# A change to a kernel

A Trainium2 kernel in Tile. Each change is traced through the code before it is run; then its result is given, and at the end why.

## The inputs

From the reference program:

~~~python
D_MODEL = 1024
BATCH = 1
SEQ = 512
DEPTH = 1
DEC_BATCH = 1
DEC_SEQ = 1024
PAST_LEN = 128
HEAD_DIM = 128
A_Q_HEADS = 8
A_KV_HEADS = 2
A_HALF_WINDOW = 128
A_BLOCK = 128
B_GROUPS = ((128, 1), (512, 4), (2048, 16))
B_HEADS = 4
B_BLOCK = 64
D_FF = 4 * D_MODEL
ROPE_THETA = 10000.0
EPS = 1e-6
NEG = -1e30
A_Q = A_Q_HEADS * HEAD_DIM
A_KV = A_KV_HEADS * HEAD_DIM
B_W = B_HEADS * HEAD_DIM
N_B = len(B_GROUPS)
D_IN = A_Q + 2 * A_KV + 3 * N_B * B_W + 2 * D_MODEL
kernel_name = "hybrid_window_dilated_encoder"
_drawn_inputs = setup_inputs
def setup_inputs(seed: int = 0) -> dict:
    key = jax.random.key(seed)
    ks = jax.random.split(key, 14)
    f32 = jnp.float32
    def nrm(k, shape, scale):
        return jax.random.normal(k, shape, f32) * scale
    return {
        "x_prompt": nrm(ks[0], (BATCH, SEQ, D_MODEL), 1.0),
        "x_sample": nrm(ks[1], (DEC_BATCH, DEC_SEQ, D_MODEL), 1.0),
        "w_in": nrm(ks[2], (DEPTH, D_MODEL, D_IN), D_MODEL ** -0.5),
        "sink": nrm(ks[3], (DEPTH, A_Q_HEADS), 0.5),
        "w_a": nrm(ks[4], (DEPTH, A_Q, D_MODEL), A_Q ** -0.5),
        "w_b": nrm(ks[5], (DEPTH, B_W, D_MODEL), B_W ** -0.5),
        "w_o": nrm(ks[6], (DEPTH, D_MODEL, D_MODEL), D_MODEL ** -0.5),
        "g_pre_mix": 1.0 + nrm(ks[7], (DEPTH, D_MODEL), 0.1),
        "g_post_mix": 1.0 + nrm(ks[8], (DEPTH, D_MODEL), 0.1),
        "g_pre_mlp": 1.0 + nrm(ks[9], (DEPTH, D_MODEL), 0.1),
        "g_post_mlp": 1.0 + nrm(ks[10], (DEPTH, D_MODEL), 0.1),
        "w_1": nrm(ks[11], (DEPTH, D_MODEL, D_FF), D_MODEL ** -0.5),
        "w_2": nrm(ks[12], (DEPTH, D_FF, D_MODEL), D_FF ** -0.5),
    }
def setup_inputs(seed=0):
    import zlib
    import numpy as np
    out = dict(_drawn_inputs(seed))
    spreads = {}
    factors = {'sink': 8.0}
    for name, (base, spread) in spreads.items():
        noise = np.random.default_rng([zlib.crc32(name.encode()), seed]).standard_normal(out[name].shape)
        drawn = base * np.exp(spread * noise) if base else spread * noise
        out[name] = __import__('jax').numpy.asarray(drawn.astype(out[name].dtype))
    for name, factor in factors.items():
        out[name] = (out[name] * factor).astype(out[name].dtype)
    return out
~~~

## The kernel

This version passes the check below. Parts that the changes do not touch are left out, as marked.

~~~python
from contextlib import ExitStack
import numpy as np
import concourse.bass as bass
import concourse.tile as tile
from concourse import mybir
from concourse._compat import with_exitstack
F32 = mybir.dt.float32
F32R = mybir.dt.float32r
BF16 = mybir.dt.bfloat16
AF = mybir.ActivationFunctionType
ALU = mybir.AluOpType
PSUM = bass.MemoryType.PSUM
DRAM = bass.MemoryType.DRAM
D = 1024
HD = 128
P = 128
KT = D // P
DFF = 4096
# ... lines 19 to 22 left out
SEQS = (512, 1024)
BIG = 3.0e38
T = sum(SEQS)
OFF = (0, SEQS[0])
NT = T // 512
NR = T // P
def _table():
    half, L = HD // 2, max(SEQS)
    inv = np.power(np.float64(10000.0), -np.arange(half, dtype=np.float64) / half).astype(np.float32)
    ang = (np.arange(L, dtype=np.float32)[None, :] * inv[:, None]).astype(np.float32).astype(np.float64)
# ... lines 33 to 42 left out
    out += [band(p, p, 64), same(4)]
    return np.concatenate(out, 1).astype(np.float32)
M_A, M_1, M_2L, M_3L, M_2S, M_3S, M_END = np.cumsum([0, 384, 256, 384, 128, 128, 128]).tolist()
@with_exitstack
def encoder_kernel(ctx: ExitStack, tc: tile.TileContext, A: dict, outs: dict):
    nc = tc.nc
    w_in, w_a, w_b, w_o, w_1, w_2 = (A[k][0] for k in ("w_in", "w_a", "w_b", "w_o", "w_1", "w_2"))
    xs = [A[k][0].rearrange("(r p) d -> r p d", p=P) for k in ("x_prompt", "x_sample")]
    ys = [outs[k][0].rearrange("(r p) d -> r p d", p=P) for k in ("y_prompt", "y_sample")]
# ... lines 52 to 63 stand in the diff
    nc.sync.dma_start(ident, A["ident"])
    mhalf = fixed.tile([P, 1], F32, name="mhalf")
    nc.vector.memset(mhalf, -0.5)
    nsink = fixed.tile([P, AQ], F32, name="nsink")
    ones = fixed.tile([1, P], F32, name="ones")
    nc.vector.memset(ones, 1.0)
    def bcast(pool, src, n, name, **kw):
        t = pool.tile([P, n], F32, name=name, **kw)
        nc.sync.dma_start(t, bass.AP(tensor=src.tensor, offset=src.offset, ap=[[0, P], [1, n]]))
        return t
    def load_w(src, kt, cols):
        raw = wp.tile([P, kt, cols], F32, tag="raw", name="raw", bufs=2)
        wh = wp.tile([P, kt, cols], F32R, tag="wH", name="wH")
        wl = wp.tile([P, kt, cols], F32R, tag="wL", name="wL")
        nc.sync.dma_start(raw, src.rearrange("(k p) f -> p k f", p=P))
        nc.scalar.activation(wh, raw, AF.Copy)
        nc.gpsimd.tensor_sub(wl, raw, wh.bitcast(F32))
        return wh, wl
    def split(h, l, src):
        nc.scalar.activation(h, src, AF.Copy)
        nc.vector.tensor_sub(l, src, h.bitcast(F32))
    def mm3(out, sh, sl, mh, ml, first, last):
        nc.tensor.matmul(out, sh, mh, start=first, stop=False)
        nc.tensor.matmul(out, sh, ml, start=False, stop=False)
        nc.tensor.matmul(out, sl, mh, start=False, stop=last)
    def mm_tile():
        return ps.tile([P, 512], F32, tag="mm", name="mm")
    def rstd(st):
        nc.vector.tensor_scalar(st[:, 0:1], st[:, 0:1], 1.0 / D, EPS, op0=ALU.mult, op1=ALU.add)
        nc.gpsimd.tensor_tensor(st[:, 2:3], st[:, 0:1], mhalf, op=ALU.pow)
        return st[:, 2:3]
    def rms(pool, src, junk):
        st = pool.tile([P, 3], F32, tag="rs", name="rs", bufs=4)
        nc.scalar.activation(junk, src, AF.Square, accum_out=st[:, 0:1])
        return rstd(st)
    def to_T(pools, xn, hH, hL, cols):
        pts = [p.tile([P, 4, P], F32, tag=tag, name="pt", bufs=4 if tag == "py" else None) for p, tag in pools]
        for b, pt in enumerate(pts):
            for k in range(4):
                nc.tensor.transpose(pt[:, k, :], xn[:, (4 * b + k) * P:(4 * b + k + 1) * P], ident)
        for b, pt in enumerate(pts):
            split(hH[:, 4 * b:4 * b + 4, cols], hL[:, 4 * b:4 * b + 4, cols], pt)
    hpool = tc.alloc_tile_pool(name="hT", bufs=1, reuse_waits="tile")
    hH = hpool.tile([P, KT, T], F32R, name="hH")
    hL = hpool.tile([P, KT, T], F32R, name="hL")
    psb = tc.alloc_tile_pool(name="psb", bufs=2, space=PSUM, reuse_waits="tile")
    aw = tc.alloc_tile_pool(name="aw", bufs=2, side="right", reuse_waits="tile")
    ST = [aw.tile([P, BH, 2, 3, L // P], F32, name=f"ST{i}", bufs=1) for i, L in enumerate(SEQS)]
    ST1 = [aw.tile([P, BH, 2, L // P], F32, name=f"ST1{i}", bufs=1) for i, L in enumerate(SEQS)]
    tab = aw.tile([P, 2, max(SEQS)], F32, name="tab", bufs=1)
    mask = aw.tile([P, M_END], F32, name="mask", bufs=1)
    def qk_tile(which, si, dt):
        return aw.tile([P, 2, SEQS[si]], dt, tag=f"{which}{si}", name=f"{which}{si}", bufs=1)
    held = {}
    def qk_held(which, si, dt):
        if (which, si, dt) not in held:
            held[which, si, dt] = qk_tile(which, si, dt)
        return held[which, si, dt]
    loads, units, last_use, due = [], [], [], []
    def add_load(src, kt, cols):
        loads.append((src, kt, cols))
        last_use.append(None)
        return len(loads) - 1
    def add_unit(ls, fn):
        for n in ls:
            last_use[n] = len(units)
        units.append(fn)
    raws, ws = {}, {}
    def start_load(n):
        src, kt, cols = loads[n]
        raws[n] = wp.tile([P, kt, cols], F32, tag="raw", name="raw", bufs=2)
        nc.sync.dma_start(raws[n], src.rearrange("(k p) f -> p k f", p=P))
    def end_load(n):
        src, kt, cols = loads[n]
        raw = raws.pop(n)
        wh = wp.tile([P, kt, cols], F32R, tag="wH", name="wH")
        wl = wp.tile([P, kt, cols], F32R, tag="wL", name="wL")
        for kk in (slice(0, 2), slice(2, 4)) if n < 2 else (slice(0, kt),):
            nc.scalar.activation(wh[:, kk], raw[:, kk], AF.Copy)
            (nc.vector if n == 1 and kk.start else nc.gpsimd).tensor_sub(wl[:, kk], raw[:, kk], wh[:, kk].bitcast(F32))
        ws[n] = wh, wl
    later = []
    def z_units(n, t, done):
        tk = slice(t * 512, (t + 1) * 512)
        st = {}
        def unit(k):
            if k == 0:
                st["p"] = mm_tile()
            wh, wl = ws[n]
# ... lines 153 to 157 left out
    def rope_units(n, t, which, plane, folded, out):
        si = int(t * 512 >= OFF[1])
        L = SEQS[si]
        R, b = L // P, (t * 512 - OFF[si]) // 512
        tk = slice(b * 512, (b + 1) * 512)
        def done(p):
            whole = qk_held(which, si, F32R if plane is None else F32)
            o = out[si] = whole if plane is None else whole[:, plane]
            zs = aw.tile([P, 512], F32, tag="zs", name="zs")
            zc = aw.tile([P, 512], F32, tag="zc", name="zc", bufs=1)
            ov, cv, sv = zc if plane is None else o[:, tk], zc, zs
            if folded:
                ov = o.rearrange("k (r p) -> k p r", p=P)[:, b * 512 // R:(b + 1) * 512 // R]
                cv, sv = (v.rearrange("k (p r) -> k p r", r=R) for v in (zc, zs))
            later.append(lambda: nc.vector.tensor_mul(zc, p, tab[:, 0, tk]))
            later.append(lambda: nc.vector.tensor_mul(zs[0:64], p[64:128], tab[64:128, 1, tk]))
            later.append(lambda: nc.vector.tensor_mul(zs[64:128], p[0:64], tab[0:64, 1, tk]))
            later.append(lambda: nc.vector.tensor_add(ov, cv, sv))
            if plane is None:
                later.append(lambda: nc.scalar.activation(o[:, 0, tk], zc, AF.Copy))
                later.append(lambda: nc.vector.tensor_sub(o[:, 1, tk], zc, o[:, 0, tk].bitcast(F32)))
        z_units(n, t, done)
    def gate_units(F):
        n = add_load(w_in[:, GB + F * P:GB + (F + 1) * P], KT, P)
        for t in range(NT):
            def done(p, t=t):
                gt = aw.tile([P, 512], F32, tag="zs", name="gt")
                evac(gt, p)
                nc.sync.dma_start(g_dr[F * P:(F + 1) * P, t * 512:(t + 1) * 512], gt)
# ... lines 187 to 196 left out
    def v_units(ls, kind, out, part=None):
        size = lambda s: len(range(s.start, s.stop, s.step or 1))
        todo = [[(si, j, pk)] for si in range(2) for j, pk in enumerate(picks(kind, si))]
# ... lines 200 to 207 left out
        while i < len(joined):
            grp = [joined[i]]
            one = lambda g: len(g) == 1 and size(g[0][2]) == P
# ... lines 211 to 215 left out
    def v_pair(ls, grp, out):
        st = {}
        def unit(jj, q):
# ... lines 219 to 223 left out
            for k in (2 * q, 2 * q + 1):
                wh, wl = ws[ls[k // 4]]
                mm3(st["p"][:m, jj, :], hH[:, k, pk], hL[:, k, pk], wh[:, k % 4, :], wl[:, k % 4, :],
                    k == 0, k == KT - 1)
            if jj == len(grp) - 1 and q == 3:
# ... lines 229 to 232 left out
                if len(grp) == 2:
                    si, j, _ = grp[0][0]
                    nc.scalar.copy(out[si][:, j:j + 2, :], p)
                else:
                    lo = 0
# ... lines 238 to 245 left out
    def evac(out, src):
        ev[0] += 1
        if ev[0] % 2:
            nc.scalar.copy(out, src)
        else:
            nc.vector.tensor_copy(out, src)
    def q_of(t, i):
        return t[:, i * P:(i + 1) * P]
    class Block:
        def __init__(self, hd, si, i):
            self.hd, self.si, self.i = hd, si, i
        def scores(self):
            kind, kT, qT, v, vc, head = (self.hd[x] for x in ("kind", "kT", "qT", "v", "vc", "head"))
            si, i = self.si, self.i
            L = SEQS[si]
# ... lines 261 to 268 left out
                st = aw.tile([P, 3], F32, tag="st", name="st", bufs=4)
# ... lines 270 to 309 left out
        def turn(self):
            sizes = self.sizes
            pt = psb.tile([P, len(sizes), P], F32, tag="pt", name="pt")
            self.pT = pT = aw.tile([P, len(sizes), P], F32, tag="pT", name="pT")
            a = 0
            for b, z in enumerate(sizes):
                nc.tensor.transpose(pt[:z, b, :], self.s[:, a:a + z], ident)
                a += z
            b = 0
            while b < len(sizes):
                e = b + 1
                while e < len(sizes) and sizes[e] == sizes[b]:
                    e += 1
                evac(pT[:sizes[b], b:e], pt[:sizes[b], b:e])
                b = e
# ... lines 325 to 344 left out
        for si, L in enumerate(SEQS):
            n = L // P
            tp = psb.tile([8 * n, P], F32, tag="pt", name="tp")
# ... lines 348 to 368 left out
    GB = AQ * HD + 2 * AKV * HD + 9 * 512
# ... lines 370 to 377 left out
        heads.append(dict(kind=kind, kT=kT, qT={}, v=v, vc=vc, head=head, row=o_row))
# ... lines 379 to 471 left out
    xt, xh = {}, (slice(0, 512), slice(512, D))
    def start_row(r):
        xt[r] = qk_held("kq"[r // 2 % 2], 1, F32)[:, r % 2]
        for cc in xh if r == 0 else (slice(0, D),):
            nc.sync.dma_start(xt[r][:, cc], row(xs, r)[:, cc])
    def norm_row(r):
        x = xt[r]
        junk = aw.tile([P, D], BF16, tag="zs", name="junk")
        if r:
            rs = rms(aw, x, junk)
        else:
            st = aw.tile([P, 3], F32, tag="rs", name="rs", bufs=4)
# ... lines 484 to 488 left out
            rs = rstd(st)
        for cc in (slice(0, D),) if r else xh:
# ... lines 491 to 501 left out
    for cc in xh:
# ... lines 503 to 532 left out
    slot = 0
# ... lines 534 to 557 left out
    pe.__exit__(None, None, None)
    aw.release()
    def gate(F, pool, tag, bufs):
        wh, wl = load_w(w_in[:, GB + F * P:GB + (F + 1) * P], KT, P)
        for t in range(NT):
            gt = pool.tile([P, 512], F32, tag=tag, name="gt", bufs=bufs)
            p = mm_tile()
            tk = slice(t * 512, (t + 1) * 512)
            for k in range(KT):
                mm3(p, wh[:, k], wl[:, k], hH[:, k, tk], hL[:, k, tk], k == 0, k == KT - 1)
            evac(gt, p)
            nc.sync.dma_start(g_dr[F * P:(F + 1) * P, t * 512:(t + 1) * 512], gt)
            yield
    mg = tc.alloc_tile_pool(name="mg", bufs=1, reuse_waits="tile")
    def merge(h, t):
        tk = slice(t * 512, (t + 1) * 512)
        si = int(t * 512 >= OFF[1])
        og = mg.tile([P, 3, 512], F32, tag="og", name="og")
        nc.sync.dma_start(og, o_dr.rearrange("(g p) f -> g p f", p=P)[AQ + h::BH, :, tk].rearrange("g p f -> p g f"))
        fb = mg.tile([P, 3, 512], F32, tag="fb", name="fb")
        src = f_dr[si][h, :, t * 512 - OFF[si]:(t + 1) * 512 - OFF[si]]
        nc.sync.dma_start(fb, bass.AP(tensor=src.tensor, offset=src.offset, ap=[[0, P]] + list(src.ap)))
# ... lines 580 to 582 left out
        nc.sync.dma_start(o_dr[(AQ + h) * P:(AQ + h + 1) * P, tk], og[:, 0])
    units = [(h, t) for t in range(NT) for h in range(BH)]
    for F in range(7, 16):
        for i, _ in enumerate(gate(F, mg, "gt", 2)):
            if units and (F + i) % 2:
                merge(*units.pop(0))
    mg.release()
    m1 = tc.alloc_tile_pool(name="m1", bufs=2, side="right", reuse_waits="tile")
    def load_o(j, t):
        oh = m1.tile([P, 512], F32R, tag="oH", name="oH", bufs=6)
        ol = m1.tile([P, 512], F32R, tag="oL", name="oL", bufs=6)
        raw = m1.tile([P, 512], F32, tag="ro", name="ro", bufs=3)
        nc.sync.dma_start(raw, o_dr[j * P:(j + 1) * P, t * 512:(t + 1) * 512])
        split(oh, ol, raw)
# ... lines 597 to 599 left out
    def sig(sg, b, F, t):
        nc.sync.dma_start(sg, g_dr[(b * KT + F) * P:(b * KT + F + 1) * P, t * 512:(t + 1) * 512])
        nc.scalar.activation(sg, sg, AF.Sigmoid)
        return sg
    hpool.release()
    psb.release()
    act = tc.alloc_tile_pool(name="act", bufs=3, reuse_waits="tile")
    pb = tc.alloc_tile_pool(name="pb", bufs=5, space=PSUM, reuse_waits="tile")
    def act_tile(dt=F32R):
        return (act.tile([P, KT, 512], dt, tag="aH", name="aH"), act.tile([P, KT, 512], dt, tag="aL", name="aL"))
    mT = []
    for t in range(NT):
        mH, mL = act_tile()
        mT.append((mH, mL))
        sa = [sg_tile(0) for _ in range(KT)]
        for br, (j0, j1), w in ((0, (0, AQ), w_a), (1, (AQ, AQ + BH), w_b)):
            acc = [mm_tile() if F < 3 else pb.tile([P, 512], F32, tag="m5", name="m5") for F in range(KT)]
            for j in range(j0, j1):
                wh, wl = load_w(w[(j - j0) * P:(j - j0 + 1) * P, :], 1, D)
                oh, ol = load_o(j, t)
                for F in range(KT):
                    fc = slice(F * P, (F + 1) * P)
                    mm3(acc[F], wh[:, 0, fc], wl[:, 0, fc], oh, ol, j == j0, j == j1 - 1)
            for F in range(KT):
                if br == 0:
                    sg = sig(sa[F], 0, F, t)
                    with tc.high_priority(400):
                        nc.vector.tensor_mul(sg, acc[F], sg)
                else:
                    sg = sig(sg_tile(1), 1, F, t)
                    with tc.high_priority(400):
                        nc.vector.tensor_mul(sg, acc[F], sg)
                    nc.vector.tensor_add(sa[F], sg, sa[F])
# ... lines 633 to 648 stand in the diff
            src, kt, cols = srcs[i]
            wraw[i] = wp.tile([P, kt, cols], F32, tag="raw", name="raw", bufs=2)
            nc.sync.dma_start(wraw[i], src.rearrange("(k p) f -> p k f", p=P))
    def w_split(i):
        if i < len(srcs):
            src, kt, cols = srcs[i]
            raw = wraw.pop(i)
            wh = wp.tile([P, kt, cols], F32R, tag="wH", name="wH")
            wl = wp.tile([P, kt, cols], F32R, tag="wL", name="wL")
            nc.scalar.activation(wh, raw, AF.Copy)
            nc.gpsimd.tensor_sub(wl, raw, wh.bitcast(F32))
            wsp[i] = wh, wl
    class Rows:
        def __init__(self, t):
            self.t = t
            self.sq = [yp.tile([P, 3], F32, tag="sq", name="sq", bufs=8) for _ in range(4)]
            self.yt = [yp.tile([P, D], F32, tag="yt", name="yt", bufs=4) for _ in range(4)]
            self.x, self.rs = {}, {}
        def squares(self, r, c, p, out=None):
            nc.scalar.activation(p if out is None else out, p, AF.Square, accum_out=self.sq[r][:, c:c + 1])
# ... lines 669 to 676 stand in the diff
                nc.gpsimd.tensor_add(st[:, 0:1], st[:, 0:1], st[:, 1:2])
            nc.gpsimd.tensor_scalar(st[:, 0:1], st[:, 0:1], 1.0 / D, EPS, op0=ALU.mult, op1=ALU.add)
            nc.gpsimd.tensor_tensor(st[:, 2:3], st[:, 0:1], mhalf, op=ALU.pow)
# ... lines 680 to 694 stand in the diff
            nc.scalar.activation(self.yt[r], self.x[r], AF.Square, accum_out=st[:, 0:1])
            return st
        def pre_factor(self, r, st):
            self.rs[r] = self.factor(st, False)
# ... lines 699 to 708 stand in the diff
    def py_tile(tag):
        if tag == "mm":
            return mm_tile()
        return pm.tile([P, 512], F32, tag=tag, name="py", bufs=4 if tag == "py" else 1)
    last = None
    mid = tc.manual_schedule()
    mid.__enter__()
    for i in range(3):
        w_start(i)
    w_split(0)
    w_split(1)
# ... lines 720 to 727 stand in the diff
        if last:
            for r in {0: (0, 1), 1: (2,), 2: (3,)}.get(spot, ()):
                last.first(r)
        w_split(i + 2)
        if last and spot < 4:
            last.second(spot)
        wh, wl = wsp.pop(i)
        mH, mL = mT[t]
        for r in (1, 2, 3, 0) if c and end else range(4):
            if kk == 0:
                py[c, r] = py_tile("py" if not c or (end and not r) else "mm" if r else "pt")
            rr = slice(r * P, (r + 1) * P)
            for k in range(2):
                K = 2 * kk + k
                mm3(py[c, r], mH[:, K, rr], mL[:, K, rr], wh[:, k], wl[:, k], K == 0, K == KT - 1)
        if last and 2 <= spot <= 5:
            last.turn(spot - 2, *(("mm", "mm") if spot < 4 else ("pt", "py") if end else ("py", "py")))
        for r in {3: (0, 1), 4: (2,), 5: (3,)}.get(spot, ()):
            cur.evac(r, 0, py[0, r])
        if spot == 7 and not end:
            for r in range(4):
                cur.load_x(r)
                cur.evac(r, 1, py[1, r])
# ... lines 751 to 918 stand in the diff
def kernel(**inputs):
    import concourse.bacc as _bacc
    from concourse.bass_utils import run_bass_kernel_spmd as _run
    nc = _bacc.Bacc("TRN2", target_bir_lowering=False, num_devices=1)
    given = {name: np.ascontiguousarray(inputs[name]) for name in _INS}
    given["ident"] = np.eye(P, dtype=np.float32)
    given["tab"] = _table()
    given["mask"] = _mask()
    arrays, args = {}, {}
    for name, a in given.items():
        arrays[f"in_{name}"] = a
        args[name] = nc.dram_tensor(f"in_{name}", a.shape, mybir.dt.from_np(a.dtype), kind="ExternalInput").ap()
    outs = {name: nc.dram_tensor(f"out_{name}", shape, F32, kind="ExternalOutput").ap() for name, shape in _OUTS}
# ... lines 932 to 934 left out
    return tuple(r.results[0][f"out_{name}"] for name, _ in _OUTS)
~~~

## The check

Each version is built for the chip and then run in the instruction-level simulator with its race detector on. The run must end, and the outputs must be finite and agree with the reference within bounds. A version can fail by a data race, a semaphore race, a deadlock, NaN or inf, wrong values, a read of memory that it has not written, or a refusal by the build. The simulator fills memory that was never written with NaN and refuses most reads of bytes that still belong to an earlier tile. Tile gives a tile its slot at its first write; tiles of one tag take their slots in the order in which the code first writes them, while other ready work may be reordered; a deadlock over slots is found when the kernel is built.

## Change 1, to the kernel above

~~~diff
--- before.py
+++ after.py
@@ -52,12 +52,14 @@
     R0 = SEQS[0] // P
     row = lambda v, r: v[0][r] if r < R0 else v[1][r - R0]
     fixed = ctx.enter_context(tc.tile_pool(name="fixed", bufs=1))
-    wp = ctx.enter_context(tc.tile_pool(name="wp", bufs=3))
+    wp = tc.alloc_tile_pool(name="wp", bufs=3)
     dram = ctx.enter_context(tc.tile_pool(name="dram", bufs=1, space=DRAM))
     ps = ctx.enter_context(tc.tile_pool(name="ps", bufs=3, space=PSUM))
     o_dr = dram.tile([(AQ + 3 * BH) * P, T], F32, name="o_dr")
     g_dr = dram.tile([2 * D, T], F32, name="g_dr")
     x2_dr = dram.tile([NR, P, D], F32, name="x2_dr")
+    h2_dr = dram.tile([NT, P, KT, 512], F32, name="h2_dr")
+    u_dr = dram.tile([DFF, T], F32, name="u_dr")
     f_dr = [dram.tile([BH, 3, L], F32, name=f"f_dr{i}") for i, L in enumerate(SEQS)]
     s_dr = [dram.tile([BH, 2, L], F32, name=f"s_dr{i}") for i, L in enumerate(SEQS)]
     ident = fixed.tile([P, P], F32, name="ident")
@@ -633,16 +635,12 @@
                     split(mH[:, F, :], mL[:, F, :], sa[F])
     pb.release()
     m1.release()
-    b4 = tc.alloc_tile_pool(name="b4", bufs=1, reuse_waits="tile")
     yp = tc.alloc_tile_pool(name="yp", bufs=1, side="right", reuse_waits="tile")
-    xp = tc.alloc_tile_pool(name="xp", bufs=2, reuse_waits="tile")
     pm = tc.alloc_tile_pool(name="pm", bufs=1, space=PSUM, reuse_waits="tile")
     gpm = bcast(yp, A["g_post_mix"], D, "gpm")
     g2 = bcast(yp, A["g_pre_mlp"], D, "g2")
-    h2 = [tuple(b4.tile([P, KT, 512], F32R, tag=k, name=k) for k in ("bH", "bL"))]
     steps = [(t, c, kk) for t in range(NT) for c in range(2) for kk in range(4)]
     srcs = [(w_o[kk * 256:(kk + 1) * 256, c * 512:(c + 1) * 512], 2, 512) for _, c, kk in steps]
-    srcs += [(w_1[:, 0:P], KT, P), (w_2[0:P, :], 1, D), (w_1[:, P:2 * P], KT, P)]
     wraw, wsp = {}, {}
     def w_start(i):
         if i < len(srcs):
@@ -669,8 +667,8 @@
         def evac(self, r, c, p):
             nc.scalar.copy(self.yt[r][:, c * 512:(c + 1) * 512], p)
             self.squares(r, c, p)
-        def load_x(self, r, at=None):
-            self.x[r] = (yp if r < 2 else xp).tile([P, D], F32, tag="xt", name="xt", bufs=2) if at is None else at
+        def load_x(self, r):
+            self.x[r] = yp.tile([P, D], F32, tag="xt", name="xt", bufs=4)
             nc.sync.dma_start(self.x[r], row(xs, 4 * self.t + r))
         def factor(self, st, both):
             if both:
@@ -680,15 +678,11 @@
             return st[:, 2:3]
         def post_factor(self, r):
             self.rs[r] = self.factor(self.sq[r], True)
-        def post(self, r, p=None):
+        def post(self, r):
             y = self.yt[r]
-            if p is None:
-                nc.vector.scalar_tensor_tensor(y, y, self.rs[r], gpm, op0=ALU.mult, op1=ALU.mult)
-            else:
-                for cc, src in ((slice(0, 512), y[:, 0:512]), (slice(512, D), p)):
-                    nc.vector.scalar_tensor_tensor(y[:, cc], src, self.rs[r], gpm[:, cc], op0=ALU.mult, op1=ALU.mult)
-        def add(self, r, eng):
-            eng.tensor_add(self.x[r], self.x[r], self.yt[r])
+            nc.vector.scalar_tensor_tensor(y, y, self.rs[r], gpm, op0=ALU.mult, op1=ALU.mult)
+        def add(self, r):
+            nc.vector.tensor_add(self.x[r], self.x[r], self.yt[r])
             nc.sync.dma_start(x2_dr[4 * self.t + r], self.x[r])
         def pre_squares(self, r):
             self.st = st = yp.tile([P, 3], F32, tag="rs", name="rs", bufs=4)
@@ -699,10 +693,16 @@
         def pre(self, r):
             nc.vector.scalar_tensor_tensor(self.yt[r], self.x.pop(r), self.rs[r], g2, op0=ALU.mult, op1=ALU.mult)
         def turn(self, r, *banks):
-            to_T([(ps if tag == "mm" else pm, tag) for tag in banks], self.yt[r], *h2[self.t], slice(r * P, (r + 1) * P))
+            hst = yp.tile([P, KT, P], F32, tag="hst", name="hst", bufs=2)
+            for b, tag in enumerate(banks):
+                pt = (ps if tag == "mm" else pm).tile([P, 4, P], F32, tag=tag, name="pt", bufs=4 if tag == "py" else None)
+                for k in range(4):
+                    nc.tensor.transpose(pt[:, k, :], self.yt[r][:, (4 * b + k) * P:(4 * b + k + 1) * P], ident)
+                evac(hst[:, 4 * b:4 * b + 4], pt)
+            nc.sync.dma_start(h2_dr[self.t][:, :, r * P:(r + 1) * P], hst)
         def first(self, r):
             self.post(r)
-            self.add(r, nc.vector)
+            self.add(r)
         def second(self, r):
             self.pre_factor(r, self.pre_squares(r))
             self.pre(r)
@@ -720,8 +720,6 @@
     for i, (t, c, kk) in enumerate(steps):
         end = t == NT - 1
         if (c, kk) == (0, 0):
-            if t:
-                h2.append(act_tile())
             cur, py = Rows(t), {}
         spot = 4 * c + kk
         w_start(i + 3)
@@ -751,168 +749,383 @@
                 cur.post_factor(r)
         if spot == 7:
             last = cur
-    xp.release()
-    ups = [tc.alloc_tile_pool(name="up", bufs=3, reuse_waits="tile")]
+    act.release()
+    wp.release()
     NC = DFF // P
-    un_ = [0]
-    def u_tile(w1, t, eng=nc.gpsimd, at=None, bank="mm"):
-        p = py_tile(bank)
-        for k in range(KT):
-            mm3(p, w1[0][:, k], w1[1][:, k], h2[t][0][:, k], h2[t][1][:, k], k == 0, k == KT - 1)
-        if at is None:
-            up = ups[un_[0] % 5 // 3]
-            un_[0] += 1
-            uh = up.tile([P, 512], F32R, tag="uH", name="uH")
-            ul = up.tile([P, 512], F32R, tag="uL", name="uL")
-        else:
-            uh, ul = at
-        v = ups[0].tile([P, 512], F32, tag="u", name="u", bufs=1)
-        nc.scalar.activation(v, p, AF.Relu)
-        if eng is nc.scalar:
-            eng.activation(v, v, AF.Square)
-        else:
-            eng.tensor_mul(v, v, v)
-        split(uh, ul, v)
-        return uh, ul
-    def mlp_row(r, us, w2s, early=False, first=False):
-        rr = slice(r % 4 * P, (r % 4 + 1) * P)
-        for half in range(2):
-            cc = slice(half * 512, (half + 1) * 512)
-            if not early:
-                p = pf.tile([P, 512], F32, tag="p2", name="p2")
+    HF = NC // 2
+    ws = tc.alloc_tile_pool(name="ws", bufs=1, reuse_waits="tile")
+    ma = tc.alloc_tile_pool(name="ma", bufs=1, reuse_waits="tile")
+    class Split:
+        def __init__(self):
+            self.at = {}
+        def get(self, name, k):
+            return self.at[name](k)
+    def hi_lo(pool, tag, shape, bufs):
+        return (pool.tile(shape, F32R, tag=f"{tag}H", name=f"{tag}H", bufs=bufs),
+                pool.tile(shape, F32R, tag=f"{tag}L", name=f"{tag}L", bufs=bufs))
+    def cut(dst, src, eng):
+        h, l = dst
+        nc.scalar.activation(h, src, AF.Copy)
+        eng.tensor_sub(l, src, h.bitcast(F32))
+    V, G = nc.vector, nc.gpsimd
+    def left(x, y, kt, ss, s4, out, tiles, eng, at):
+        a, b = slice(0, kt), slice(kt, 2 * kt)
+        def sums():
+            eng["S3"].tensor_sub(ss()[:, b], x()[:, a], y()[:, a])
+            eng["S1"].tensor_add(y()[:, a], y()[:, a], y()[:, b])
+            eng["S2"].tensor_sub(ss()[:, a], y()[:, a], x()[:, a])
+            eng["S4"].tensor_sub(s4(), x()[:, b], ss()[:, a])
+        def one(names, tag, src):
+            def go():
+                t = tiles(tag)
+                cut(t, src(), eng[names[0]])
+                for i, n in enumerate(names):
+                    out.at[n] = lambda k, i=i: (t[0][:, i * kt + k], t[1][:, i * kt + k])
+            return go
+        return [(at[0], sums), (at[1], one(("P1", "P2"), "wc", x)), (at[2], one(("P6", "P7"), "wc", ss)),
+                (at[3], one(("P5", "P4"), "wc", y)), (at[4], one(("P3",), "w4", s4))]
+    banks = {}
+    clock = [0]
+    class Quad:
+        def __init__(self, kt, width, done, lhs, rhs):
+            self.kt, self.width, self.done, self.lhs, self.rhs = kt, width, done, lhs, rhs
+        def bank(self):
+            name = min(banks, key=lambda n: banks[n][0])
+            pool, tag = banks[name][1:]
+            banks[name] = (1 << 30, pool, tag)
+            return name, pool.tile([P, 512], F32, tag=tag, name=tag, bufs=1)[:, :self.width]
+        def free(self, name):
+            clock[0] += 1
+            banks[name] = (clock[0],) + banks[name][1:]
+        def mul(self, p, name, first, last):
+            rhs = self.rhs()
+            for k in range(self.kt):
+                sh, sl = self.lhs.get(name, k)
+                mh, ml = rhs.get(name, k)
+                s, e = first and k == 0, last and k == self.kt - 1
+                nc.tensor.matmul(p, sh, mh, start=s, stop=False, skip_group_check=True)
+                nc.tensor.matmul(p, sh, ml, start=False, stop=False, skip_group_check=True)
+                nc.tensor.matmul(p, sl, mh, start=False, stop=e, skip_group_check=True)
+        def keep(self, name, src):
+            t = self.temp(name)
+            nc.scalar.copy(t, src)
+            return t
+        def step(self, name):
+            if name == "P1":
+                self.na, self.a = self.bank()
+                self.mul(self.a, "P1", True, True)
+                self.p1 = self.keep("p1", self.a)
+            elif name == "P2":
+                ne, e = self.bank()
+                self.mul(e, "P2", True, True)
+                self.done(11, self.p1, e)
+                self.free(ne)
+            elif name == "P6":
+                self.mul(self.a, "P6", False, True)
+                self.u2 = self.keep("u2", self.a)
+            elif name == "P7":
+                self.nb, self.b = self.bank()
+                self.mul(self.b, "P7", True, True)
+            elif name == "P5":
+                self.mul(self.a, "P5", False, True)
+                u4 = self.keep("u4", self.a)
+                self.done(22, u4, self.b)
+            elif name == "P4":
+                self.mul(self.b, "P4", False, True)
+                self.done(21, self.u2, self.b)
+                self.free(self.nb)
+            elif name == "P3":
+                self.mul(self.a, "P3", False, True)
+                self.done(12, None, self.a)
+                self.free(self.na)
+    def run(quads):
+        def groups(i, s):
+            if i < len(quads):
+                for at, fn in quads[i][1]:
+                    if at == s:
+                        fn()
+        for s in range(7):
+            groups(0, s)
+        for i in range(len(quads) + 1):
+            q = quads[i][0] if i < len(quads) else None
+            old = quads[i - 1][0] if i else None
+            for s, (who, name) in enumerate(((q, "P1"), (old, "P4"), (old, "P3"), (q, "P2"), (q, "P6"), (q, "P7"), (q, "P5"))):
+                if who:
+                    who.step(name)
+                if q:
+                    for fn in quads[i][2].get(s, ()):
+                        fn()
+                groups(i + 1, s)
+    last.load_x(0)
+    last.evac(0, 1, py[1, 0])
+    last.post_factor(0)
+    pm.release()
+    pw = tc.alloc_tile_pool(name="pw", bufs=1, space=PSUM, reuse_waits="tile")
+    for r in range(5):
+        banks[f"pw{r}"] = (0, pw, f"w{r}")
+    def mv1_groups(t, pool, out):
+        made = {}
+        def start():
+            for n in range(3):
+                made[n] = hi_lo(pool, f"m{n}", [P, 4, 2, 256], 1)
+            made[3] = hi_lo(pool, "m3", [P, 4, 256], 1)
+            for names, n, i in ((("P1", 0, 0), ("P5", 0, 1), ("P2", 1, 0), ("P3", 1, 1), ("P6", 2, 0), ("P7", 2, 1))):
+                out.at[names] = lambda k, n=n, i=i: (made[n][0][:, k, i], made[n][1][:, k, i])
+            out.at["P4"] = lambda k: (made[3][0][:, k], made[3][1][:, k])
+        def load(k):
+            made["raw", k] = raw = ws.tile([P, 2, 512], F32, tag="hr", name="hr", bufs=1)
+            nc.sync.dma_start(raw, h2_dr[t][:, k::4])
+        def sums(k):
+            raw = made["raw", k]
+            x, y = raw[:, 0], raw[:, 1]
+            lo, hi = slice(0, 256), slice(256, 512)
+            made["ss", k] = ss = ws.tile([P, 2, 256], F32, tag="hs", name="hs", bufs=1)
+            V.tensor_sub(ss[:, 1], y[:, hi], x[:, hi])
+            V.tensor_sub(x[:, hi], x[:, hi], x[:, lo])
+            V.tensor_sub(ss[:, 0], y[:, hi], x[:, hi])
+        def part(k, n):
+            at = lambda tl: tuple(v[:, k] for v in tl)
+            if n == 3:
+                t4 = ws.tile([P, 256], F32, tag="h4", name="h4", bufs=1)
+                G.tensor_sub(t4, made["raw", k][:, 1, 0:256], made["ss", k][:, 0])
+                cut(at(made[3]), t4, V)
             else:
-                p = py_tile("py")
-            for i, ((uh, ul), (wh, wl)) in enumerate(zip(us, w2s)):
-                mm3(p, uh[:, rr], ul[:, rr], wh[:, 0, cc], wl[:, 0, cc], i == 0, i == len(us) - 1)
-            if early:
-                nc.scalar.copy(acc[r][:, cc], p)
-            elif first:
-                evac(acc[r][:, cc], p)
+                src = made["ss", k] if n == 2 else made["raw", k][:, n].rearrange("p (i c) -> p i c", i=2)
+                cut(at(made[n]), src, V if n else G)
+        g = [start]
+        for k in range(4):
+            g += [lambda k=k: load(k), lambda k=k: sums(k), lambda k=k: part(k, 0), lambda k=k: part(k, 1),
+                  lambda k=k: part(k, 3), lambda k=k: part(k, 2)]
+        return g
+    def small(names, width):
+        def temp(self_name):
+            return ws.tile([P, 512], F32, tag=self_name, name=self_name, bufs=1)[:, :width]
+        return temp
+    E1 = {"S3": G, "S1": G, "S2": V, "S4": V, "P1": G, "P6": G, "P5": V, "P3": V}
+    def quad1(t, f, rhs):
+        st = {}
+        lhs = Split()
+        def load():
+            for n, c in (("x", f), ("y", f + HF)):
+                st[n] = ws.tile([P, KT, P], F32, tag="raw", name="raw", bufs=4)
+                nc.sync.dma_start(st[n], w_1[:, c * P:(c + 1) * P].rearrange("(k p) f -> p k f", p=P))
+        def room():
+            st["ss"] = ws.tile([P, KT, P], F32, tag="ss", name="ss", bufs=2)
+            st["s4"] = ws.tile([P, 4, P], F32, tag="s4", name="s4", bufs=2)
+        def tiles(tag):
+            return hi_lo(ws, tag, [P, KT, P] if tag == "wc" else [P, 4, P], 4 if tag == "wc" else 2)
+        def done(which, kept, p):
+            c, half = (f if which < 20 else f + HF), (which % 10 - 1)
+            if which in (11, 21):
+                pass
+            key = "uc" if which < 20 else "ud"
+            if key not in st:
+                st[key] = ws.tile([P, 512], F32, tag=key, name=key, bufs=2)
+                st[key, "n"] = 0
+            cc = slice(half * 256, half * 256 + 256)
+            u = st[key][:, cc]
+            if which == 12:
+                nc.scalar.activation(u, p, AF.Relu)
+                V.tensor_mul(u, u, u)
             else:
-                nc.vector.tensor_add(acc[r][:, cc], acc[r][:, cc], p)
-    def load_w2(c):
-        return load_w(w_2[c * P:(c + 1) * P, :], 1, D)
-    spare = act_tile(F32)
-    acc = [v.rearrange("p (r h) c -> p r (h c)", h=2)[:, r] for v in spare for r in range(4)]
-    w1, w2 = wsp[len(steps)], wsp[len(steps) + 1]
+                V.tensor_add(u, kept, p)
+                V.scalar_tensor_tensor(u, u, 0.0, u, op0=ALU.max, op1=ALU.mult)
+            st[key, "n"] += 1
+            if st[key, "n"] == 2:
+                nc.sync.dma_start(u_dr[c * P:(c + 1) * P, t * 512:(t + 1) * 512], st[key])
+        q = Quad(4, 256, done, lhs, lambda: rhs)
+        q.temp = small(None, 256)
+        g = [(0, room)] + left(lambda: st["x"], lambda: st["y"], 4, lambda: st["ss"], lambda: st["s4"], lhs, tiles, E1,
+                               (0, 2, 4, 6, 6))
+        return q, g, load
+    rhs1 = [Split() for _ in range(NT)]
+    todo = [quad1(t, f, rhs1[t]) for t in range(NT) for f in range(HF)]
+    prep = mv1_groups(0, ma, rhs1[0])
+    todo[0][2]()
+    for g in prep[:2]:
+        g()
+    todo[1][2]()
+    for g in prep[2:]:
+        g()
+    extra = [dict() for _ in todo]
+    def put(i, s, fn):
+        extra[i].setdefault(s, []).append(fn)
+    for i in range(len(todo)):
+        if i + 2 < len(todo):
+            put(i, 0, todo[i + 2][2])
     for r in range(4):
-        last.squares(r, 1, py[1, r], last.yt[r][:, 512:])
-    for r in range(4):
-        last.load_x(r, acc[r + 4] if r > 1 else None)
-    for r in range(4):
-        last.post_factor(r)
-    last.post(0, py[1, 0])
-    last.add(0, nc.vector)
-    last.pre_factor(0, last.pre_squares(0))
-    last.post(1, py[1, 1])
-    last.add(1, nc.gpsimd)
-    u = [u_tile(w1, 0, nc.scalar, bank="pt")]
-    last.pre(0)
-    last.post(2, py[1, 2])
-    last.add(2, nc.vector)
-    u.append(u_tile(w1, 1, nc.scalar, bank="py"))
-    last.turn(0, "mm", "mm")
-    mlp_row(0, [u[0]], [w2], True)
-    last.pre_factor(1, last.pre_squares(1))
-    last.pre(1)
-    mlp_row(1, [u[0]], [w2], True)
-    last.pre_factor(2, last.pre_squares(2))
-    last.post(3, py[1, 3])
-    last.add(3, nc.vector)
-    last.pre(2)
-    mlp_row(2, [u[0]], [w2], True)
-    mlp_row(3, [u[0]], [w2], True)
-    last.turn(1, "mm", "mm")
-    last.pre_factor(3, last.pre_squares(3))
-    last.pre(3)
-    for r in range(4, 8):
-        if r > 5:
-            last.turn(r - 4, "mm", "mm")
-        mlp_row(r, [u[1]], [w2], True)
-    w_split(len(steps) + 2)
-    u.append(u_tile(w1, 2, nc.scalar))
-    mid.__exit__(None, None, None)
-    yp.release()
-    pm.release()
-    pf = tc.alloc_tile_pool(name="pf", bufs=5, space=PSUM, reuse_waits="tile")
-    ups.append(tc.alloc_tile_pool(name="up1", bufs=2, reuse_waits="tile"))
+        def tail_a(r=r):
+            last.load_x(r)
+            last.evac(r, 1, py[1, r])
+            last.post_factor(r)
+        if r:
+            put(0, 1 + r, tail_a)
+        put(1, 1 + r, lambda r=r: last.first(r))
+        put(2, 1 + r, lambda r=r: last.second(r))
+        put(3, 1 + r, lambda r=r: last.turn(r, "mm", "mm"))
+    right = {}
+    def swap():
+        yp.release()
+        right["mb"] = tc.alloc_tile_pool(name="mb", bufs=1, side="right", reuse_waits="tile")
+    put(4, 0, swap)
+    for t in (1, 2):
+        n = len(mv1_groups(t, ma, Split()))
+        for j in range(n):
+            def later_(t=t, j=j):
+                if j == 0:
+                    right["g", t] = mv1_groups(t, right["mb"] if t == 1 else ma, rhs1[t])
+                right["g", t][j]()
+            i0 = (t - 1) * HF + 5
+            put(i0 + j // 3, 1 + 2 * (j % 3), later_)
+    rhs2 = [Split() for _ in range(8)]
+    pools = {}
+    def load2(j, kk):
+        ts = []
+        for h in range(2):
+            raw = pools["s"].tile([P, 2, 512], F32, tag="wr", name="wr", bufs=2)
+            f = 16 * h + 2 * j + kk
+            nc.sync.dma_start(raw, w_2[f * P:(f + 1) * P, :].rearrange("p (i c) -> p i c", i=2))
+            ts.append(raw)
+        pools["raw", j, kk] = ts
+    def mv2_groups(j):
+        out = rhs2[j]
+        made = {}
+        def start(n):
+            mp = pools["m"]
+            if n < 3:
+                made[n] = tuple(mp.tile([P, 2, 2, 512], F32R, tag="mp", name="mp", bufs=10) for _ in range(2))
+                for i, name in enumerate((("P1", "P5"), ("P2", "P3"), ("P6", "P7"))[n]):
+                    out.at[name] = lambda k, n=n, i=i: (made[n][0][:, k, i], made[n][1][:, k, i])
+            else:
+                made[3] = tuple(mp.tile([P, 2, 512], F32R, tag="m4", name="m4", bufs=4) for _ in range(2))
+                out.at["P4"] = lambda k: (made[3][0][:, k], made[3][1][:, k])
+        def sums(kk):
+            x, y = pools["raw", j, kk]
+            made["ss", kk] = ss = pools["s"].tile([P, 2, 512], F32, tag="ws", name="wss", bufs=2)
+            G.tensor_sub(ss[:, 1], y[:, 1], x[:, 1])
+            G.tensor_sub(x[:, 1], x[:, 1], x[:, 0])
+            V.tensor_sub(ss[:, 0], y[:, 1], x[:, 1])
+        def part(kk, n):
+            if n not in made:
+                start(n)
+            at = tuple(v[:, kk] for v in made[n])
+            x, y = pools["raw", j, kk]
+            if n == 3:
+                t4 = pools["s"].tile([P, 512], F32, tag="w4s", name="w4s", bufs=1)
+                V.tensor_sub(t4, y[:, 0], made["ss", kk][:, 0])
+                cut(at, t4, G)
+            else:
+                cut(at, made["ss", kk] if n == 2 else (x, y)[n], V if n else G)
+        g = []
+        for kk in range(2):
+            g += [lambda kk=kk: load2(j, kk), lambda kk=kk: sums(kk), lambda kk=kk: part(kk, 0), lambda kk=kk: part(kk, 1),
+                  lambda kk=kk: part(kk, 3)]
+        g += [lambda kk=kk: part(kk, 2) for kk in range(2)]
+        return g
+    E2 = {"S3": G, "S1": G, "S2": V, "S4": V, "P1": V, "P6": V, "P5": V, "P3": G}
+    rows_of = u_dr.rearrange("(h j k p) t -> j h p k t", h=2, j=8, p=P)
+    rss = {}
+    def quad2(j, rp):
+        st = {}
+        lhs = Split()
+        tk = slice(rp * 256, rp * 256 + 256)
+        def load():
+            st["raw"] = raw = pools["s"].tile([P, 4, 256], F32, tag="ur", name="ur", bufs=2)
+            for h in range(2):
+                nc.sync.dma_start(raw[:, 2 * h:2 * h + 2], rows_of[j, h][:, :, tk])
+        def room():
+            st["ss"] = pools["s"].tile([P, 4, P], F32, tag="us", name="us", bufs=1)
+            st["s4"] = pools["s"].tile([P, 2, P], F32, tag="us4", name="us4", bufs=1)
+        def tiles(tag):
+            return hi_lo(pools["s"], tag, [P, 4, P] if tag == "wc" else [P, 2, P], 4 if tag == "wc" else 2)
+        def done(which, kept, p):
+            r, cc = 2 * rp + which // 20, slice((which % 10 - 1) * 512, (which % 10) * 512)
+            y = acc[r][:, cc]
+            if j == 0:
+                if which == 12:
+                    nc.scalar.copy(y, p)
+                else:
+                    V.tensor_add(y, kept, p)
+            else:
+                if kept is not None:
+                    G.tensor_add(y, y, kept)
+                V.tensor_add(y, y, p)
+        q = Quad(2, 512, done, lhs, lambda: rhs2[j])
+        def temp(name):
+            return pools["s"].tile([P, 512], F32, tag=name, name=name, bufs=1)
+        q.temp = temp
+        g = [(0, room)] + left(lambda: st["raw"][:, :, 0:P], lambda: st["raw"][:, :, P:], 2, lambda: st["ss"],
+                               lambda: st["s4"], lhs, tiles, E2, (0, 2, 4, 6, 6))
+        return q, g, load
+    todo1 = todo
+    run([(q, g, x) for (q, g, _), x in zip(todo1, extra)])
+    right["mb"].release()
+    ma.release()
+    ws.release()
+    pools["s"] = sp = tc.alloc_tile_pool(name="sp", bufs=1, reuse_waits="tile")
+    pools["m"] = mp = tc.alloc_tile_pool(name="mp", bufs=1, reuse_waits="tile")
     ap_ = tc.alloc_tile_pool(name="acc", bufs=1, side="right", reuse_waits="tile")
-    acc += [ap_.tile([P, D], F32, name=f"acc{r}") for r in range(8, NR)]
+    acc = [ap_.tile([P, D], F32, name=f"acc{r}") for r in range(NR)]
     gpf = bcast(ap_, A["g_post_mlp"], D, "gpf")
-    for c in range(NC - 2):
-        w2 = load_w2(c) if c else w2
-        w1 = load_w(w_1[:, (c + 1) * P:(c + 2) * P], KT, P) if c else wsp[len(steps) + 2]
-        un = []
-        for t in range(NT):
-            un.append(u_tile(w1, t))
-            if c == NC - 3 and t == NT - 1:
-                break
-            for r in range(4 * t, 4 * t + 4) if c or t == NT - 1 else ():
-                mlp_row(r, [u[t]], [w2], first=c == 0)
-        held, u = u[-1], un
-    w2s = [load_w2(NC - 2)]
-    w1 = load_w(w_1[:, (NC - 1) * P:], KT, P)
-    w2s.append(load_w2(NC - 1))
-    un = [u_tile(w1, 0, nc.scalar)]
-    xr = b4.tile([P, 4, D], F32, tag="bH", name="xr")
-    w2x = b4.tile([P, 3, 1, D], F32R, tag="bL", name="w2x")
-    raw = wp.tile([P, 1, D], F32, tag="raw", name="raw", bufs=2)
-    nc.sync.dma_start(raw[:, 0], w_2[(NC - 3) * P:(NC - 2) * P, :])
-    nc.scalar.activation(w2x[:, 0], raw, AF.Copy)
-    nc.gpsimd.tensor_sub(w2x[:, 1], raw, w2x[:, 0].bitcast(F32))
-    rss = {}
     def squares(r):
         st = ap_.tile([P, 4], F32, tag="rs", name="rs", bufs=4)
-        junk = ups[0].tile([P, D], BF16, tag="u", name="junk", bufs=1)
-        if r < NR - 1:
-            nc.scalar.activation(junk, acc[r], AF.Square, accum_out=st[:, 0:1])
-            return st
-        for half in range(2):
-            cc = slice(half * 512, (half + 1) * 512)
-            nc.scalar.activation(junk[:, cc], acc[r][:, cc], AF.Square, accum_out=st[:, half:half + 1])
-        nc.gpsimd.tensor_add(st[:, 0:1], st[:, 0:1], st[:, 1:2])
+        junk = sp.tile([P, D], BF16, tag="ws", name="junk", bufs=2)
+        nc.scalar.activation(junk, acc[r], AF.Square, accum_out=st[:, 0:1])
         return st
     def factor(r, st):
         nc.gpsimd.tensor_scalar(st[:, 0:1], st[:, 0:1], 1.0 / D, EPS, op0=ALU.mult, op1=ALU.add)
         nc.gpsimd.tensor_tensor(st[:, 2:3], st[:, 0:1], mhalf, op=ALU.pow)
         rss[r] = st[:, 2:3]
-    def finish(r):
+    def finish(r, xr):
         c0, c1 = slice(0, 512), slice(512, D)
         for cc in (c0, c1):
             nc.vector.scalar_tensor_tensor(acc[r][:, cc], acc[r][:, cc], rss[r], gpf[:, cc], op0=ALU.mult, op1=ALU.mult)
         for cc, eng in ((c0, nc.gpsimd), (c1, nc.vector)):
-            eng.tensor_add(acc[r][:, cc], acc[r][:, cc], xr[:, r % 4, cc])
+            eng.tensor_add(acc[r][:, cc], acc[r][:, cc], xr[:, cc])
         for cc in (c1, c0):
             nc.sync.dma_start(row(ys, r)[:, cc], acc[r][:, cc])
-    ctx.enter_context(tc.manual_schedule())
-    un.append(u_tile(w1, 1, nc.scalar, (w2x[:, 2, 0, 0:512], w2x[:, 2, 0, 512:])))
-    un_[0] += 1
-    for r in range(4):
-        nc.sync.dma_start(xr[:, r], x2_dr[r])
-    for t in range(NT):
-        for r in range(4 * t, 4 * t + 4):
-            if t == NT - 1:
-                mlp_row(r, [held, u[t], un[t]], [(w2x[:, 0], w2x[:, 1])] + w2s)
-            else:
-                mlp_row(r, [u[t], un[t]], w2s)
-            st = squares(r)
-            if r == NR - 1:
-                factor(r, st)
-            if r:
-                finish(r - 1)
-                if r + 3 < NR:
-                    nc.sync.dma_start(xr[:, (r - 1) % 4], x2_dr[r + 3])
-            if r < NR - 1:
-                factor(r, st)
-            if r == 3:
-                un.append(u_tile(w1, 2, nc.scalar))
-    finish(NR - 1)
-    pf.release()
+    todo = [quad2(j, rp) for j in range(8) for rp in range(6)]
+    extra = [dict() for _ in todo] + [dict()]
+    prep = mv2_groups(0)
+    todo[0][2]()
+    for g in prep:
+        g()
+    todo[1][2]()
+    for i in range(len(todo)):
+        if i + 2 < len(todo):
+            put(i, 0, todo[i + 2][2])
+    for j in range(1, 8):
+        n = 12
+        gs = {}
+        def later2(j=j, k=0, gs=gs):
+            if not gs:
+                gs[0] = mv2_groups(j)
+            gs[0][k]()
+        spots = [(0, 3), (1, 1), (1, 3), (1, 5), (2, 1), (2, 3), (3, 1), (3, 3), (3, 5), (4, 1), (5, 6), (5, 6)]
+        for k, (q, s) in enumerate(spots):
+            put(6 * (j - 1) + q, s, lambda later2=later2, k=k: later2(k=k))
+    xrs = {}
+    def load_xr(rp):
+        xrs[rp] = mp.tile([P, 2, D], F32, tag="mp", name="xr", bufs=10)
+        nc.sync.dma_start(xrs[rp], x2_dr[2 * rp:2 * rp + 2].rearrange("r p d -> p r d"))
+    def end_a(r):
+        factor(r, squares(r))
+    for rp in range(6):
+        put(42 + max(rp - 1, 0), 1, lambda rp=rp: load_xr(rp))
+        if rp < 5:
+            put(43 + rp, 3, lambda rp=rp: end_a(2 * rp + 1))
+            put(43 + rp, 4, lambda rp=rp: end_a(2 * rp))
+            put(43 + rp, 5, lambda rp=rp: finish(2 * rp + 1, xrs[rp][:, 1]))
+            put(43 + rp, 6, lambda rp=rp: finish(2 * rp, xrs[rp][:, 0]))
+    run([(q, g, x) for (q, g, _), x in zip(todo, extra)])
+    for r in (11, 10):
+        end_a(r)
+        finish(r, xrs[5][:, r - 10])
+    mid.__exit__(None, None, None)
+    pw.release()
     ap_.release()
-    ups[1].release()
-    ups[0].release()
-    b4.release()
-    act.release()
+    mp.release()
+    sp.release()
 _INS = ["x_prompt", "x_sample", "w_in", "sink", "w_a", "w_b", "w_o", "g_pre_mix", "g_post_mix",
         "g_pre_mlp", "g_post_mlp", "w_1", "w_2"]
 _OUTS = [("y_prompt", (1, 512, 1024)), ("y_sample", (1, 1024, 1024))]
~~~

### Trace

1. Hunks in order.
- Hunk 1: `wp` becomes a manually released pool; DRAM tiles `h2_dr` [3,128,8,512] and `u_dr` [4096,1536] are added.
- Hunk 2: pools `b4`, `xp`, list `h2` and three extra `srcs` are removed.
- Hunk 3: `load_x` uses tag `xt` in `yp`, bufs 4.
- Hunk 4: `post` and `add` lose their options; both run on VectorE.
- Hunk 5: `turn` evacuates transposes into `hst` (bufs 2) and stores to `h2_dr`.
- Hunk 6: no `act_tile()` for `h2`.
- Hunk 7: `act`, `wp`, `pm` are released; both MLP matmuls become seven-product block schemes with PSUM `pw` (tags w0..w4), pools `ws`, `ma`, `mb`, `sp`, `mp`, `acc`.

2. PSUM banks. `ps` has 3 banks, `pw` 5: total 8. After the loop at t=2, `py_tile("py" if not c or (end and not r) else "mm" if r else "pt")` puts `py[1,0]` in `pm` and `py[1..3]` in `mm`. `last.evac(0, 1, py[1, 0])` precedes `pm.release()`. The three `mm` tiles are read by `tail_a` in quad 0, before `turn(r, "mm", "mm")` in quad 3 asks for the slots.

3. Bank picking. Quad 0: P1 w0, P2 w1 (freed), P7 w2. Quad 1: P1 w3, old P4 frees w2, P3 frees w0, P2 w4, P7 w1. At most three are held, so `min` never returns a held bank.

4. Accumulating after a stop. P6, P5, P3 use `first=False` on bank `a`. The Trainium skill, "PSUM — Partial Sum Buffer", states that the last flag leaves the written-bits set and that a first matmul covering that bank × quadrant clears them. Each tile owns its bank, and P1 starts with `start=True`, so the sums add. `keep` reads are ordered with the next matmul on the same tile by Tile's tracking.

5. Algebra, MLP1. Stationary x1,x2 (chunk f), y1,y2 (chunk f+16); moving a1,a2 (K-lo, two token halves), b1,b2.
- Left: S3=x1−y1, S1=y1+y2 in place, S2=S1−x1, S4=x2−S2. S3 is written before the in-place add.
- Right: T3=b2−a2, T1=a2−a1, T2=b2−T1, T4=b1−T2.
- C11=x1a1+x2b1; u2=P1+S2T2; C12=u2+S1T1+S4b2; C21=u2+S3T3+y2T4; C22=u4+S3T3.
- C12, coefficient of a2: −S2+S1=x1; of b2: S2+S4=x2; of a1: x1+S2−S1=0.
- C21, a1: x1+S2=y1+y2, then y2T4 gives −y2a1, leaving y1; a2: −S2−S3+y2=0; b1: y2; b2: S2+S3−y2=0. Both are exact.
`done(22, u4, self.b)` reads `b` before P4 adds to it. `h2_dr[t][:, k::4]` pairs K=k with k+4, matching `a`, `b` slices with kt=4. MLP2 has the same form with rows `16h+2j+kk` on both operands; row `2rp + which//20` and column half `which%10−1` match.

6. Slot rotation of `wc` (bufs 4, three per quad). With `at=(0,2,4,6,6)`, quad i+1's x tile comes at s=2 and takes the slot of quad i−1's y, last read by P4 at s=1. The ss tile at s=4 takes quad i's x slot (P2, s=3); y at s=6 takes quad i's ss slot (P7, s=5). `w4` bufs 2: the s=6 write reuses quad i−1's slot, read at s=2. `raw` bufs 4: the load for quad i+2 at iteration i reuses quad i's, last cut in iteration i−1. `p1`, `u2`, `u4` bufs 1: `u2` is read by old P4 (s=1) before the new P6 (s=4). No cycle here.

7. Are `rhs1[t]` and `h2_dr[t]` ready? `turn` for t=0,1 completes in the loop (spots 2..5); t=2 in quad 3. Groups number 25, so t=1 runs in quads 5..13, after `swap` at quad 4, in `mb`, used from quad 16.

8. t=2 reuses `ma`, bufs 1, tags m0..m3. `i0 = 16+5 = 21`; last readers of t=0 are quad 15's P4/P3 in iteration 16. Clear, and done by quad 29 before use at 32.

9. `hr`, `hs` bufs 1: order load, sums, parts 0,1,3,2, then the next load; readers precede the rewrite.

10. `mp` slots (bufs 10; six per j). j=0 first writes: n0 H,L; n1 H,L; n2 H,L last: slots 0–5. For j=1, list indices 0..9 write n0, n1 (slots 6–9) in quads 0..4; indices 10, 11 at (5,6) write n2, for which j=0's n2 (P6, P7), last read at quad 5 s=5, and n0 (P1, P5), last read at quad 5 s=6 by `who.step`, are both done: both reads precede the extras. For j=2: n0 and n1 at quad 7 find j=0's n0 (P5, quad 5 s=6) and n1 (P3, iteration 6 s=2) done; n2 at (11,6) finds j=1's n2 (P7, quad 11 s=5) and n0 (P5, s=6) done. `rhs2[j]` P6 is set before iteration 6j. `m4` bufs 4: j=2 at quad 8 reuses j=0's, last read iteration 6.

11. `xr` in tag `mp`. Allocations 0..47 are weights; j=7 holds 42–47; j=6's n0 (36,37) and n1 (38,39) free by iteration 42 s=2. xr0, xr1 are written at iteration 42 s=1, xr2 at 43, xr3 at 44: four free slots, taken. xr0 and xr1 can take n0's slots, last read in quad 41. xr4 at iteration 45 s=1 needs a freed one: xr0 finished at iteration 43 s=6. xr5 at 46 takes xr1's (44). If rotation forced xr0 onto slot 38's tile, the DMA waits for P3 at s=2, which does not depend on it, unless queued behind: its inputs were loaded earlier. A strict rotation would put xr4 on j=7's n0, read until quad 47, while `finish(8)` at iteration 47 s=5 precedes P5; allocation is from a free pool, so this does not bind.

12. `acc` reads. Quad 42+rp completes in iteration 43+rp s=2; `end_a` follows at s=3,4. j=0 writes each half before any add. `junk` [128,1024] bf16 shares tag `ws` bufs 2, after j=7's `wss` is consumed.

13. Space, MLP1 (KiB). `ws`: hr 4, hs 2, h4 1, p1/u2/u4 6, raw 16, ss 8, s4 4, wc 32, w4 8, uc/ud 8 = 89. `ma`: 3×16+8 = 56. `yp`: gpm, g2 8, yt 16, xt 16, hst 8, small ≈ 48.4; `mb` 56 replaces it. Peak 201 plus `fixed` about 1.1.

14. Space, MLP2 (KiB). `sp`: wr 8, ws 8, w4s 2, ur 8, us 2, us4 1, wc 16, w4 4, temps 6 = 55. `mp`: 80+16 = 96. `acc`: 48+4+0.1. In bytes: 56320+98304+53248+128 = 208000, plus `fixed` about 1120 = 209120, under about 212,800.

15. `wr` bufs 2 holds one (x,y) pair. Load kk=1 follows parts 0,1,3 of kk=0; part 2 reads only `ss`, bufs 2. Closed.

16. Legality. GpSimdE operands (`G.tensor_add(y, y, kept)`, cuts) are all SBUF; VectorE adds take one PSUM input. Releases: `act` then `wp` on the left; `hpool` went earlier, so order is last-in first-out. `ws` rebinds the earlier dict, whose closures ran already. `xt` for t=2: t=1's are popped by spot 3.

17. Weighing. No certain fault. Cancellation adds rounding, small against the hi/lo products. The riskiest access is `load_xr` in tag `mp` under the manual schedule, closed by `finish(2 * rp, xrs[rp][:, 0])` freeing slots earlier. A pass is expected, with slot deadlock the main residual risk.

Verdict before the run: it passes the check (chance of passing: 62 in 100).

### Result

The version passed the check. It also gave the right result on a Trainium2 chip.

## Why change 1 passed

A near version deadlocked:

~~~text
DeadlockException: Deadlock detected!
Tile raw_20783 (needed by I-20784, InstDMACopy from kernel.py::987) is waiting for a slot of tag 'raw' (without tag= or offset=, a tile's tag is its name) of pool 'sp' (bufs=3); all of that tag's slots are held by raw_20781, uraw_20726, uraw_20760.
Tile u4_20810 (needed by I-20811, InstTensorCopy from kernel.py::811) is waiting for a slot of tag 'u4' (without tag= or offset=, a tile's tag is its name) of pool 'sp' (bufs=1); all of that tag's slots are held by u4s_20764.
If the tiles on a line above must be live at the same time, raise bufs= for their tag or give some of them another tag.
  line 1145, in kernel: with tile.TileContext(nc) as tc:
~~~

From that version to this one:

~~~diff
--- before.py
+++ after.py
@@ -983,5 +983,5 @@
         ts = []
         for h in range(2):
-            raw = pools["s"].tile([P, 2, 512], F32, tag="raw", name="raw", bufs=3)
+            raw = pools["s"].tile([P, 2, 512], F32, tag="wr", name="wr", bufs=2)
             f = 16 * h + 2 * j + kk
             nc.sync.dma_start(raw, w_2[f * P:(f + 1) * P, :].rearrange("p (i c) -> p i c", i=2))
@@ -1031,10 +1031,10 @@
         tk = slice(rp * 256, rp * 256 + 256)
         def load():
-            st["raw"] = raw = pools["s"].tile([P, 4, 256], F32, tag="raw", name="uraw", bufs=3)
+            st["raw"] = raw = pools["s"].tile([P, 4, 256], F32, tag="ur", name="ur", bufs=2)
             for h in range(2):
                 nc.sync.dma_start(raw[:, 2 * h:2 * h + 2], rows_of[j, h][:, :, tk])
         def room():
             st["ss"] = pools["s"].tile([P, 4, P], F32, tag="us", name="us", bufs=1)
-            st["s4"] = pools["s"].tile([P, 2, P], F32, tag="u4", name="u4s", bufs=1)
+            st["s4"] = pools["s"].tile([P, 2, P], F32, tag="us4", name="us4", bufs=1)
         def tiles(tag):
             return hi_lo(pools["s"], tag, [P, 4, P] if tag == "wc" else [P, 2, P], 4 if tag == "wc" else 2)
~~~

The change stands on slot counts per tag. The rule comes from the code and the message: tiles of one tag share `bufs` slots, so a tag needs as many slots as it has tiles live together.

The tightest place is pool `sp`. `room` gives the next quad's `s4` its tile at s=0, and its only cut comes at s=6 (`(0, 2, 4, 6, 6)`), issued after `who.step(name)`. At that step P5 calls `self.keep("u4", self.a)`, and `temp` uses the name as the tag, with `bufs=1`.

The near version tagged `s4` as `u4` too, so `u4_20810` waited on `u4s_20764`. That tile's reader is likely queued on ScalarE behind the waiting copy. `tag="us4"` separates the two.

The near version also put the `w_2` pair and the quad loads in `raw`, bufs 3. `load2` at spot (0,3) needs two slots while two prefetched quad tiles are live, four in all. So `raw_20783` waited on `raw_20781`, `uraw_20726` and `uraw_20760`. This wait likely follows from the first, because the cut that frees a quad tile also sits at s=6; each edit alone was not run.

Now `wr` (bufs 2) holds one pair. `ur` (bufs 2) loads quad i+2 into the slot of quad i, last cut one iteration earlier.

The trace in hindsight. The pass rested on the slot checks of steps 6, 10 and 15, whose counts hold, as do the sums of steps 13 and 14. The trace missed the tightest place. Step 6 traced the first matmul's tiles; `ur` and `us4` appear only as sizes in step 14, and no step compared `temp`'s tags with the other tags in `sp`.

Step 11 is false in "`finish(8)` at iteration 47 s=5": `finish(9)` is at s=5 and `finish(8)` at s=6, after P5.

Step 11 assumed free-pool allocation under the manual schedule. Step 16 took release order and the rebinding of `ws` partly from left-out lines. The successful build and run show that neither these doubts nor the space margin became a fault.

To carry over. When a software pipeline is added in Tile, list every tag of each new pool, including tags made from a name argument. For each tag, count the tiles live together, prefetched ones included, against `bufs`.
